# A change to a kernel

A Trainium2 kernel in raw Bass. Each change is traced through the code before it is run; then its result is given, and at the end why.

## The inputs

From the reference program:

~~~python
D_MODEL = 1024
BATCH = 1
SEQ = 1024
DEPTH = 1
CHUNK = 64
Q_BLOCK = 128
PLE_DIM = 256
DEEPNORM_ALPHA = (2 * DEPTH) ** 0.25
DEEPNORM_BETA = (8 * DEPTH) ** -0.25
LN_EPS = 1e-5
RMS_EPS = 1e-6
MIX_WIDTH = D_MODEL
HEAD_DIM = 64
POOL_WIDTH = MIX_WIDTH // 4
POOL_GROUPS = 4
POOL_GROUP_DIM = POOL_WIDTH // POOL_GROUPS
POOL_WINDOWS = (2, 4, 8, 16)
SSD_WIDTH = 3 * MIX_WIDTH // 8
SSD_HEADS = SSD_WIDTH // HEAD_DIM
SSD_GROUPS = 2
SSD_STATE = 128
SSD_CONV = 4
SSD_XBC_WIDTH = SSD_WIDTH + 2 * SSD_GROUPS * SSD_STATE
SB_WIDTH = MIX_WIDTH - POOL_WIDTH - SSD_WIDTH
SB_HEADS = SB_WIDTH // HEAD_DIM
COL_POOL = 0
COL_Z = COL_POOL + POOL_WIDTH
COL_XBC = COL_Z + SSD_WIDTH
COL_DT = COL_XBC + SSD_XBC_WIDTH
COL_Q = COL_DT + SSD_HEADS
COL_K = COL_Q + SB_WIDTH
COL_V = COL_K + SB_WIDTH
IN_COLS = COL_V + SB_WIDTH
D_FF = ((8 * D_MODEL // 3 + 255) // 256) * 256
FFN_CONV = 3
kernel_name = 'hybrid_pool_ssd_stickbreak_deepnorm_trunk'
_drawn_inputs = setup_inputs
def setup_inputs(seed: int = 0) -> dict:
    key = jax.random.key(seed)
    ks = jax.random.split(key, 26)
    def nrm(k, shape, scale):
        return jax.random.normal(k, shape, jnp.float32) * scale
    dt0 = jnp.exp(jax.random.uniform(ks[6], (DEPTH, SSD_HEADS), jnp.float32, np.log(1e-3), np.log(1e-1)))
    return {
        'x': nrm(ks[0], (BATCH, SEQ, D_MODEL), 1.0),
        'p': nrm(ks[1], (DEPTH, BATCH, SEQ, PLE_DIM), 1.0),
        'w_in': nrm(ks[2], (DEPTH, D_MODEL, IN_COLS), D_MODEL ** -0.5),
        'pool_w': nrm(ks[3], (DEPTH, POOL_GROUPS, POOL_GROUP_DIM, POOL_GROUP_DIM), POOL_GROUP_DIM ** -0.5),
        'pool_scale': 1.0 + nrm(ks[4], (DEPTH, POOL_WIDTH), 0.1),
        'ssd_conv_w': nrm(ks[5], (DEPTH, SSD_CONV, SSD_XBC_WIDTH), SSD_CONV ** -0.5),
        'ssd_conv_b': nrm(ks[7], (DEPTH, SSD_XBC_WIDTH), 0.01),
        'ssd_dt_bias': dt0 + jnp.log(-jnp.expm1(-dt0)),
        'ssd_a_log': jnp.log(jax.random.uniform(ks[8], (DEPTH, SSD_HEADS), jnp.float32, 1.0, 16.0)),
        'ssd_d': 1.0 + nrm(ks[9], (DEPTH, SSD_HEADS), 0.1),
        'ssd_norm_w': 1.0 + nrm(ks[10], (DEPTH, SSD_WIDTH), 0.05),
        'w_out': nrm(ks[11], (DEPTH, MIX_WIDTH, D_MODEL), MIX_WIDTH ** -0.5 * DEEPNORM_BETA),
        'ln1_g': 1.0 + nrm(ks[12], (DEPTH, D_MODEL), 0.05),
        'ln1_b': nrm(ks[13], (DEPTH, D_MODEL), 0.01),
        'ffn_w_up': nrm(ks[14], (DEPTH, D_MODEL, 2 * D_FF), D_MODEL ** -0.5),
        'ffn_conv_w': nrm(ks[15], (DEPTH, FFN_CONV, 2 * D_FF), FFN_CONV ** -0.5),
        'ffn_conv_b': nrm(ks[16], (DEPTH, 2 * D_FF), 0.01),
        'ffn_w_down': nrm(ks[17], (DEPTH, D_FF, D_MODEL), D_FF ** -0.5 * DEEPNORM_BETA),
        'ln2_g': 1.0 + nrm(ks[18], (DEPTH, D_MODEL), 0.05),
        'ln2_b': nrm(ks[19], (DEPTH, D_MODEL), 0.01),
        'ple_w_gate': nrm(ks[20], (DEPTH, D_MODEL, D_MODEL), D_MODEL ** -0.5),
        'ple_w_proj': nrm(ks[21], (DEPTH, PLE_DIM, D_MODEL), PLE_DIM ** -0.5 * DEEPNORM_BETA),
    }
def setup_inputs(seed=0):
    import zlib
    import numpy as np
    out = dict(_drawn_inputs(seed))
    spreads = {}
    factors = {'pool_scale': 2.836,
     'ssd_conv_b': 8.0,
     'ssd_d': 2.94,
     'ssd_norm_w': 3.986,
     'ln1_b': 5.434,
     'ffn_conv_b': 8.0,
     'ln2_b': 5.693}
    for name, (base, spread) in spreads.items():
        noise = np.random.default_rng([zlib.crc32(name.encode()), seed]).standard_normal(out[name].shape)
        drawn = base * np.exp(spread * noise) if base else spread * noise
        out[name] = __import__('jax').numpy.asarray(drawn.astype(out[name].dtype))
    for name, factor in factors.items():
        out[name] = (out[name] * factor).astype(out[name].dtype)
    return out
~~~

## The kernel

This version passes the check below. Parts that the changes do not touch are left out, as marked.

~~~python
from contextlib import ExitStack
import numpy as np
import concourse.bass as bass
from concourse import mybir
F32 = mybir.dt.float32
F32R = mybir.dt.float32r
I32 = mybir.dt.int32
SIGN = -2 ** 31
ALU = mybir.AluOpType
ACT = mybir.ActivationFunctionType
P = 128
D = 1024
S = 1024
HALF = 512
KT = D // P
MT = S // P
HEAD = 64
POOL_W = 256
SSD_W = 384
SSD_HEADS = 6
STATE = 128
CONV = 4
# ... lines 23 to 31 left out
SCALE = HEAD ** -0.5
PAIRS = 3
BIG = 3.0e38
NEG = -3.0e4
COL_Z = POOL_W
COL_XBC = COL_Z + SSD_W
COL_DT = COL_XBC + SSD_W + 4 * STATE
COL_Q = COL_DT + SSD_HEADS
# ... lines 40 to 46 stand in the diff
           "C": COL_XBC + SSD_W + 2 * STATE, "z": COL_Z, "p": 0}
TURNED = ["v0", "v1", "v2", "dt"]
UNITS = [("in", 0), ("in", 1)] + [("x", i) for i in range(KT)] + [("in", i) for i in range(2, len(IN_TILES))]
OUT_ORDER = [5, 6, 7, 0, 1, 3, 2, 4]
# ... lines 51 to 57 left out
UNIT = {u: n for n, u in enumerate(UNITS)}
RAWS = 2
RINGS = 3
RING_OF = {}
# ... lines 62 to 79 stand in the diff
    return n if n < UNIT[("x", 0)] else n - KT
def projection_plan():
    p = 0
    pro = []
# ... lines 84 to 90 left out
    by_step = []
    for g, window in enumerate(WINDOWS):
        pieces = []
        for i, name in enumerate(window):
# ... lines 95 to 114 stand in the diff
                used += cost[i]
                i += 1
            by_step.append(now)
        assert i == len(pieces)
    return pro, by_step
PROLOGUE, BY_STEP = projection_plan()
PLACE = {}
for _it in PROLOGUE + [x[0] for s in BY_STEP for x in s]:
    PLACE[(_it[1], _it[2]) if _it[0] != "turn" else ("turn%d" % _it[1], _it[2])] = _it[3]
DONE_AT = [[it for it, part, parts in s if part == parts - 1] for s in BY_STEP]
# ... lines 125 to 129 left out
SPLIT_AT = {}
for _r in range(5, len(IN_TILES)):
    SPLIT_AT.setdefault(STARTS[_r - 2] + 1, []).append(_r)
def evacuated_at(*names):
    return 1 + max(s for s, d in enumerate(DONE_AT) for it in d if it[:2] in names)
# ... lines 135 to 148 stand in the diff
def task_place(name):
    pairs = [t % 4 if t < TAIL else 2 + (t - TAIL) % 2 for t in range(len(TASKS))]
    t = TASKS.index(name)
    return pairs[t], pairs[:t].count(pairs[t])
# ... lines 153 to 159 left out
def build(nc, ctx, a, out):
    kb = 1024
    top = [2 * kb]
    def put(name, shape, dt=F32, at=None):
        size = -(-4 * int(np.prod(shape[1:])) // 32) * 32
        if at is None:
            at = top[0]
            top[0] += size
        assert at + size <= 229368, (name, at, size)
        return nc.alloc_sbuf_tensor_at(name, shape, dt, offset=at)
    def sem(name):
        return ctx.enter_context(nc.semaphore(name))
    raw = put("raw", [P, RAWS, D])
# ... lines 173 to 180 stand in the diff
    st = put("ln_stats", [P, MT, 16])
    x0 = top[0]
    xh = put("x_hi", [P, KT, S], F32R)
    xl = put("x_lo", [P, KT, S], F32R)
    mh = put("mix_hi", [P, KT, S], F32R, x0)
# ... lines 186 to 191 left out
    def over(name, shape, first, dt=F32, of=0):
        assert first + (4 * int(np.prod(shape[1:])) + of * kb) / (4 * kb) <= 28, name
        return put(name, shape, dt, slot0 + (4 * first + of) * kb)
    stage = over("x_stage", [P, KT, S], 0)
    ht = over("h_tiles", [P, len(H_TILES), S], 1)
    sets = [13, 7]
    qh = [over("q_hi%d" % i, [P, S], sets[i], F32R) for i in range(2)]
# ... lines 199 to 212 stand in the diff
    hs = over("states", [P, MT, SSD_W], 15)
    cb = over("cb", [P, 2, S], 18)
    wt = [over("decayed%d" % i, [P, 2, S], (20, 25)[i]) for i in range(2)]
    ce = [over("c_scaled%d" % i, [P, 2, S], (22, 13)[i]) for i in range(2)]
# ... lines 217 to 236 left out
    h2h = over("last_h_hi", [P, PER_CHUNK, S], 15, F32R)
    h2l = over("last_h_lo", [P, PER_CHUNK, S], 17, F32R)
    last_w = [[over("last_w%d%d" % (i, j), [P, D], s_, F32R) for j, s_ in enumerate(at)]
              for i, at in enumerate(((10, 23), (19, 20)))]
# ... lines 241 to 253 stand in the diff
    split_done = sem("split_done")
# ... lines 255 to 264 stand in the diff
    dt_v = sem("dt_v")
    dt_a = sem("dt_a")
    tap_done, conv_done, silu_done = sem("tap_done"), sem("conv_done"), sem("silu_done")
# ... lines 268 to 298 left out
    def wait_evacuated(eng, p):
        eng.wait_ge(p_free[p % 2], p // 2 + 1)
    def bank_of(p):
        return ps[:, p if p < 4 else p % 2, :]
    def unit_place(n, lo):
        kind, i = UNITS[n]
# ... lines 305 to 315 left out
    def wait_ring_free(eng, n, it=0):
        if n not in RING_OF or RING_OF[n] < RINGS:
            return
        kind, i = UNITS[BY_RING[RING_OF[n] - RINGS]]
        if kind == "in":
            eng.wait_ge(p_full, PLACE[(IN_TILES[i], 1)] + 1)
# ... lines 322 to 329 left out
    def hi(n, it=0):
# ... lines 331 to 335 left out
        nc.scalar.activation(unit_place(n, False), unit_raw(n), ACT.Copy).then_inc(hi_done, 1)
    def lo(n, it=0, eng=nc.vector):
# ... lines 338 to 346 left out
    def _(eng):
# ... lines 348 to 380 left out
        with eng.Fori(0, CHUNKS - 2) as it:
            for j in range(6):
# ... lines 383 to 385 left out
                src = a["u_up"][i + 4 * it] if kind == "up" else a["u_down"][i + 2 * it]
                eng.dma_start(raw[:, n % RAWS, :], src).then_inc(raw_in[n % RAWS], 16)
# ... lines 388 to 398 left out
    def _(eng):
        mm = nc.tensor.matmul
        def three(dst, w_hi, w_lo, x_hi, x_lo, first, last):
            mm(dst, w_hi, x_hi, start=first, stop=False)
            mm(dst, w_hi, x_lo, start=False, stop=False)
            return mm(dst, w_lo, x_hi, start=False, stop=last)
        def piece(it, part, parts):
            kind, name, h, p = it
            bank = bank_of(p)
            if part == 0 and p >= 4:
                wait_evacuated(eng, p - 2 if p >= 6 else p - 4)
            if kind == "tile":
# ... lines 411 to 415 left out
                for kt in range(part * KT // parts, (part + 1) * KT // parts):
                    c = slice(kt * P, (kt + 1) * P)
                    s_ = slice(h * HALF, (h + 1) * HALF)
                    if name == "dt":
                        mm(bank, wh[:, slot, c], xh[:, kt, s_], start=kt == 0, stop=False)
                        last = mm(bank, wh[:, slot, c], xl[:, kt, s_], start=False, stop=kt == KT - 1)
                    else:
                        last = three(bank, wh[:, slot, c], wl[:, slot, c], xh[:, kt, s_], xl[:, kt, s_],
                                     kt == 0, kt == KT - 1)
# ... lines 425 to 432 stand in the diff
                mm(bank[:, 0:DTN], table("tri_le"), sm[:, 5, :], start=True, stop=True)
                last = mm(bank[:, 64:64 + DTN], table("ones"), sm[:, 5, :], start=True, stop=True)
# ... lines 435 to 481 stand in the diff
            for kind, name, h, p in PROLOGUE[:4]:
                s_ = slice(h * HALF, (h + 1) * HALF)
                i = IN_TILES.index(name)
                last = three(bank_of(p), wh[:, i, c], wl[:, i, c], xh[:, kt, s_], xl[:, kt, s_],
                             kt == 0, kt == KT - 1)
                if kt == KT - 1:
                    last.then_inc(p_full, 1)
# ... lines 489 to 505 stand in the diff
            if before and name[:2] == "sp":
                eng.wait_ge(var_done, 1)
            elif before:
                eng.wait_ge(d_free[pair], before)
            return two(pair)
        def turn(dst, src):
            return nc.tensor.transpose(dst, src, table("ident"))
        def evacuated(name):
            pair, before = task_place(name)
            eng.wait_ge(d_free[pair], before + 1)
        def out_rows(m, kts):
# ... lines 517 to 521 left out
            for kt in kts:
# ... lines 523 to 525 left out
                elif kt < 5:
                    eng.wait_ge(ssd_split, (3, 2, 4).index(kt) + 1)
# ... lines 528 to 532 left out
        for name in TASKS:
# ... lines 534 to 558 left out
            dst = bank_pair(name)
# ... lines 560 to 628 left out
        def column_tile(item, slot, n, it=0, halves=(0, 1)):
# ... lines 630 to 672 left out
        def up(t, n, it=0):
# ... lines 674 to 690 left out
        def down(n, d, it=0):
            eng.wait_ge(split_done, n + 2 + 6 * it)
            eng.wait_ge(h_done, d // 8 + 2 + 2 * it)
            for k in range(16):
# ... lines 695 to 697 left out
                s_, c = slice(h * HALF, (h + 1) * HALF), slice(j * P, (j + 1) * P)
# ... lines 699 to 703 left out
        def last_down(n, d):
            def part(k, i):
                s_, c = slice(k // 8 * HALF, (k // 8 + 1) * HALF), slice(k % 8 * P, (k % 8 + 1) * P)
# ... lines 707 to 718 left out
            for k in range(16):
# ... lines 720 to 728 left out
                part(k, 3).then_inc(dn_full, 1)
# ... lines 730 to 732 left out
        def chunk(c, n, it=0):
# ... lines 734 to 747 left out
    def _(eng):
        act = nc.scalar.activation
        def evacuate(it):
            kind, name, h, p = it
            if kind == "sums" or (kind == "turn" and name == 3):
                return
            eng.wait_ge(p_full, p + 1)
# ... lines 755 to 782 stand in the diff
        hi(UNIT[("in", 3)])
# ... lines 784 to 808 stand in the diff
            if n in CONV_AT:
                j = CONV_AT.index(n)
                for hh_ in range(2):
                    wait_evacuated(eng, PLACE[(H_TILES[j], hh_)])
                if j:
                    eng.wait_ge(conv_done, j)
                act(cv[:, j, :], ht[:, j, :], ACT.Identity, scale=param("conv_w", 4 * j + 3),
                    bias=param("conv_b", j)).then_inc(tap_done, 1)
            if n == DT_AT + 1:
                eng.wait_ge(dt_v, 1)
                act(sm[:, 2, :], sm[:, 1, :], ACT.Exp).then_inc(dt_a, 1)
                eng.wait_ge(dt_a, 1)
                act(sm[:, 2, :], sm[:, 2, :], ACT.Ln, bias=1.0)
                act(sm[:, 4, :], param("a_log", 0, DTN), ACT.Exp).then_inc(dt_a, 1)
            if n == SUMS_AT:
# ... lines 824 to 835 stand in the diff
        meet(eng, 1)
        def task(name):
            eng.wait_ge(d_full, TASKS.index(name) + 1)
            pair = task_place(name)[0]
# ... lines 840 to 842 left out
        for g in range(2):
            src, free = task("bt%d" % g)
            act(bn[:, g, :, :].rearrange("p m n -> p (m n)"), src, ACT.Copy).then_inc(free, 1)
# ... lines 846 to 849 left out
        for g in range(2):
            src, free = task("cb%d" % g)
            act(cb[:, g, :], src, ACT.Copy).then_inc(free, 1)
        def exponents(h):
            eng.wait_ge(arg_done, h + 1)
            if h >= 4:
                eng.wait_ge(d_full, TASKS.index("yy0") + 1)
            elif h >= 2:
                eng.wait_ge(sb_split, 3)
                eng.wait_ge(d_full, TASKS.index("st3") + 1)
            act(wt[h // 2 % 2][:, h % 2, :], tmp[:, :], ACT.Exp).then_inc(wexp_done, 1)
            src, free = task("cu%d" % h)
            act(ce[h // 2 % 2][:, h % 2, :], src, ACT.Exp).then_inc(free, 1)
# ... lines 863 to 878 left out
        eng.wait_ge(d_full, TASKS.index("yy1") + 1)
        hi(UNIT[("out", 5)])
        hi(UNIT[("out", 6)])
        for k in range(2):
            src, free = task("po%d" % k)
            act(mh[:, k, :], src, ACT.Copy, scale=param("pool_scale", k)).then_inc(mixh, 1)
# ... lines 885 to 892 left out
        for k, unit in enumerate(OUT_ORDER[5:]):
# ... lines 894 to 896 left out
            act(mh[:, 2 + i, :], cv[:, i, :], ACT.Copy).then_inc(mixh, 1)
        def gain_bias(m):
            eng.wait_ge(t_full, m + 1)
            for kt in range(KT):
                last = act(acc[:, kt, m * P:(m + 1) * P], two(2 + m % 2)[:, kt * P:(kt + 1) * P], ACT.Identity,
                           scale=param("ln1_g", kt), bias=param("ln1_b", kt))
# ... lines 903 to 925 left out
        def tap(c, t, it=0):
# ... lines 927 to 935 left out
        def gate(c, i, it=0):
# ... lines 937 to 948 left out
        def chunk(c, n, it=0):
# ... lines 950 to 977 left out
        for h in range(2):
            eng.wait_ge(*((half_full, 1) if h == 0 else (u_full, LAST_UP + 1)))
            s_ = slice(h * HALF, (h + 1) * HALF)
            act(cf[:, 1, s_], two(LAST_UP % 2)[:, s_], ACT.Identity, scale=param("ff_w", 3 * (4 * c + 3) + 2),
                bias=param("ff_b", 4 * c + 3)).then_inc(half_tap, 1)
        for m in range(MT):
# ... lines 984 to 988 left out
            act(on[:, m % 4, :], two(m % 2), ACT.Identity, scale=st[:, m, 13:14],
                bias=st[:, m, 12:13]).then_inc(o_nrm, 1)
    @block.vector
    def _(eng):
        v = nc.vector
        chained = [0]
        def link(ins):
            chained[0] += 1
            ins.then_inc(dve_chain, 1)
            eng.wait_ge(dve_chain, chained[0])
        def evacuate(it):
            kind, name, h, p = it
            if kind == "sums":
                eng.wait_ge(p_full, p + 1)
                v.tensor_copy(sm[:, 6:8, :], ps[:, p % 2, 0:128].rearrange("p (k n) -> p k n", k=2)[:, :, 0:DTN]
                              ).then_inc(p_free[p % 2], 1)
                wait_evacuated(eng, p)
                v.tensor_tensor(sm[:, 8, :], sm[:, 7, :], sm[:, 6, :], ALU.subtract).then_inc(decay_done, 1)
            elif kind == "turn" and name == 3:
                eng.wait_ge(p_full, p + 1)
                f = slice(4 * h * SSD_HEADS, 4 * (h + 1) * SSD_HEADS)
                by_tile = lambda ap: ap.rearrange("p (m n) -> p m n", m=4)
                src = by_tile(ps[:, p % 2, :])
                link(v.tensor_tensor(by_tile(sm[:, 0, f]), src[:, :, 0:SSD_HEADS],
# ... lines 1013 to 1021 stand in the diff
        def split_dt(n):
            eng.wait_ge(hi_done, n + 1)
            second = lambda ap: ap.rearrange("p (k c) -> p k c", k=KT)[:, :, HEAD:HEAD + SSD_HEADS]
# ... lines 1025 to 1030 stand in the diff
        for it in PROLOGUE[:4]:
            evacuate(it)
        lo(UNIT[("in", 3)])
# ... lines 1034 to 1067 stand in the diff
                    split_dt(UNIT[("in", r)])
                else:
                    lo(UNIT[("in", r)])
            for j, at in enumerate(TAPS_AT):
                if n in at:
# ... lines 1073 to 1075 left out
                    ins = v.scalar_tensor_tensor(out=cv[:, j, b:], in0=ht[:, j, :S - b],
# ... lines 1077 to 1080 left out
                    else:
                        ins.then_inc(conv_done, 1)
            if n == DT_AT:
                wait_evacuated(eng, PLACE[("turn3", 1)])
                v.tensor_scalar(sm[:, 1, :].bitcast(I32), sm[:, 0, :].bitcast(I32), SIGN, None,
                                ALU.bitwise_or).then_inc(dt_v, 1)
            if n == DT_AT + 2:
# ... lines 1088 to 1090 left out
                v.scalar_tensor_tensor(out=sm[:, 5, :], in0=sm[:, 3, :], scalar=-1.0, in1=sm[:, 4, :],
                                       op0=ALU.mult, op1=ALU.mult).then_inc(dt_v, 1)
        meet(eng, 1)
        def task(name):
            eng.wait_ge(d_full, TASKS.index(name) + 1)
            pair = task_place(name)[0]
            return two(pair), d_free[pair]
        def evacuated(name):
            pair, before = task_place(name)
            eng.wait_ge(d_free[pair], before + 1)
        eng.wait_ge(dt_a, 4)
        for k in range(4):
            src, free = task("xt%d" % k)
            for c in range(2):
                ch = 2 * k + c
                ins = v.tensor_tensor(heads(xdt[:, ch, :]), heads(src[:, c * HALF:c * HALF + SSD_W]),
                                      per_head(3, ch), ALU.mult)
                (ins.then_inc(free, 1) if c else ins.then_inc(xdt_done, 1))
        def argument(h):
            src, _ = task("cu%d" % h)
            if h:
                eng.wait_ge(wexp_done, h)
            for c in range(MT):
                t = slice(c * P, (c + 1) * P)
                ins = v.scalar_tensor_tensor(out=tmp[:, t], in0=src[:, t],
                                             scalar=sm[:, 6, c * SSD_HEADS + h:c * SSD_HEADS + h + 1],
                                             in1=table("cap_le"), op0=ALU.subtract, op1=ALU.min)
            ins.then_inc(arg_done, 1)
        def decayed(h):
# ... lines 1120 to 1124 left out
            v.tensor_tensor(c_, c_, cv[:, 5 + g, :], ALU.mult).then_inc(wt_done, 1)
        def gated(i):
            src, free = task("yy%d" % i)
            eng.wait_ge(silu_done, 10)
            v.scalar_tensor_tensor(out=cv[:, i, :], in0=cv[:, i, :], scalar=param("ssd_d", i), in1=src,
                                   op0=ALU.mult, op1=ALU.add).then_inc(free, 1)
            evacuated("yy%d" % i)
            v.tensor_tensor(cv[:, i, :], cv[:, i, :], ht[:, 7 + i, :], ALU.mult).then_inc(hg_done, 1)
        for g in range(PAIRS):
            v.tensor_copy(mh[:, 5 + g, :], sb[:, g, :]).then_inc(mixh, 1)
        for k in range(4):
            src, free = task("st%d" % k)
            for c in range(2 if k < 3 else 1):
# ... lines 1138 to 1141 left out
                ins = v.tensor_tensor(hs[:, ch + 1, :], hs[:, ch + 1, :], src[:, c * HALF:c * HALF + SSD_W], ALU.add)
# ... lines 1143 to 1180 left out
        src, free = task("rm0")
# ... lines 1182 to 1244 left out
        def conv(c, t, it=0):
# ... lines 1246 to 1254 left out
        def product(c, i, it=0):
# ... lines 1256 to 1266 left out
        def add_down(c, it=0, by_half=False, ks=range(16)):
# ... lines 1268 to 1286 left out
        def chunk(c, n, it=0):
# ... lines 1288 to 1336 left out
        for m in range(MT):
# ... lines 1338 to 1345 left out
            v.scalar_tensor_tensor(out=st[:, m, 12:13], in0=st[:, m, 12:13], scalar=-1.0, in1=st[:, m, 13:14],
                                   op0=ALU.mult, op1=ALU.mult).then_inc(o_aff, 1)
# ... lines 1348 to 1350 left out
        v.tensor_tensor(on[:, m % 4, :], on[:, m % 4, :], lnb[:, :], ALU.add).then_inc(o_last, 1)
    @block.gpsimd
    def _(eng):
        g = nc.gpsimd
        chained = [0]
        def link(ins):
            chained[0] += 1
            ins.then_inc(pool_chain, 1)
            eng.wait_ge(pool_chain, chained[0])
        def doubled(dst, src, k, rows, done=None):
            link(g.tensor_copy(dst[rows, :k], src[rows, :k]))
            ins = g.tensor_tensor(dst[rows, k:], src[rows, k:], src[rows, :S - k], ALU.add)
            if done is None:
                link(ins)
            else:
                ins.then_inc(done, 1)
# ... lines 1367 to 1370 left out
        for ch in range(MT):
            if ch % 2:
                pair, before = task_place("xt%d" % (ch // 2))
                eng.wait_ge(d_free[pair], before + 1)
            else:
                eng.wait_ge(xdt_done, ch // 2 + 1)
            g.tensor_tensor(heads(xw[:, ch, :]), heads(xdt[:, ch, :]), per_head(8, ch),
                            ALU.mult).then_inc(xw_done, 1)
        every, upper = slice(0, P), slice(HEAD, P)
        def mean_and_rest(i):
            eng.wait_ge(pool_scaled, i + 1)
            link(g.tensor_tensor(pb[:, 0:16], pb[:, 0:16], table("pool_cnt")[:, 16 * i:16 * i + 16], ALU.mult))
            g.tensor_tensor(ht[:, 10 + i, :], pb[:, :], ht[:, 10 + i, :], ALU.subtract).then_inc(pooled, 1)
# ... lines 1384 to 1387 left out
        for k in range(PAIRS):
            eng.wait_ge(mixh, k + 1)
            g.tensor_tensor(ml[:, 5 + k, :], sb[:, k, :], mh[:, 5 + k, :].bitcast(F32),
                            ALU.subtract).then_inc(sb_split, 1)
# ... lines 1392 to 1400 left out
        for m in range(MT - 1):
            if m in GAIN_ON_VECTOR:
                eng.wait_ge(o_gain, GAIN_ON_VECTOR.index(m) + 1)
# ... lines 1404 to 1406 left out
            g.tensor_tensor(on[:, m % 4, :], on[:, m % 4, :], lnb[:, :], ALU.add).then_inc(o_bias, 1)
# ... lines 1408 to 1410 left out
def _tables():
    i, j = np.arange(P)[:, None], np.arange(P)[None, :]
    one = lambda c: np.broadcast_to(c, (P, P)).astype(np.float32)
    cnt = np.ones((P, P), np.float32)
    for tile in range(2):
# ... lines 1416 to 1424 stand in the diff
def _columns(v):
    return v.reshape(-1, P).T
def kernel(**inputs):
# ... lines 1428 to 1471 left out
~~~

## The check

Each version is built for the chip and then run in the instruction-level simulator with its race detector on. The run must end, and the outputs must be finite and agree with the reference within bounds. A version can fail by a data race, a semaphore race, a deadlock, NaN or inf, wrong values, a read of memory that it has not written, or a refusal by the build. The simulator fills memory that was never written with NaN and refuses most reads of bytes that still belong to an earlier tile.

## Change 1, to the kernel above

~~~diff
--- before.py
+++ after.py
@@ -40,7 +40,7 @@
 COL_K = COL_Q + 384
 COL_V = COL_K + 384
 H_TILES = ["x0", "x1", "x2", "B0", "B1", "C0", "C1", "z0", "z1", "z2", "p0", "p1"]
-WINDOWS = [["v1", "q1", "k1", "x0", "x1", "x2"], ["v2", "q2", "k2", "B0", "B1", "C0"],
+WINDOWS = [["x0", "v1", "q1", "k1", "x1", "x2"], ["B0", "v2", "q2", "k2", "B1", "C0"],
            ["dt", "C1", "z0", "z1", "z2", "p0", "p1"]]
 IN_TILES = ["v0", "q0", "k0"] + [t for w in WINDOWS for t in w]
 IN_COLS = {"q": COL_Q, "k": COL_K, "v": COL_V, "x": COL_XBC, "B": COL_XBC + SSD_W,
@@ -62,18 +62,21 @@
 for _n, _u in enumerate(UNITS):
     if _u[0] in ("in", "gate", "up", "down") and _n < len(UNITS) - 2:
         RING_OF[_n] = len(RING_OF)
-TABLES = ["ident", "ones", "tri_le", "mask_lt", "cap_lt", "cap_le", "neg_ge", "neg_lt",
+TABLES = ["ident", "ones", "tri_le", "cap_le", "cap_gt",
           "pool_cnt", "rms_0", "rms_1", "rms_2", "from_first", "from_last"]
-STEPS = [(g, qh, kb, hd) for g in range(PAIRS) for qh in range(2)
-         for kb in range(4 * qh + 3, -1, -1) for hd in range(2)]
-NSTEP = len(STEPS)
-PER_PAIR = NSTEP // PAIRS
-def first_col(n):
-    _, qh, kb, _ = STEPS[n]
-    return max(0, P * kb - HALF * qh)
-def on_diagonal(n):
-    _, qh, kb, _ = STEPS[n]
-    return kb >= 4 * qh
+Z_TICKS = (0, 3, 6, 14, 17, 20, 23, 25)
+BLOCK_TICK = {3: 6, 2: 17, 1: 23, 0: 27}
+PER_PAIR = 30
+NTICK = PAIRS * PER_PAIR
+Z_AT = {PER_PAIR * g + t: MT * g + i for g in range(PAIRS) for i, t in enumerate(Z_TICKS)}
+AV_TASKS = [(g, k, kb) for g in range(PAIRS) for k in (3, 2, 1, 0) for kb in range(2 * k + 1, -1, -1)]
+TASK_AT = {PER_PAIR * g + BLOCK_TICK[k] + 2 * k + 1 - kb: i for i, (g, k, kb) in enumerate(AV_TASKS)}
+TASKS_A_PAIR = len(AV_TASKS) // PAIRS
+LAG = 2
+def z_block(n):
+    return n // MT, MT - 1 - n % MT
+def weight_column(b):
+    return {7: 0, 6: 2048, 5: 3840, 4: 0, 3: 1280, 2: 2304, 1: 3072, 0: 3584}[b]
 def ple_item(kind, j):
     return (2 * j if j > 1 else j) + (0 if kind == "gate" else 1 if j > 1 else 2)
 def raw_place(n):
@@ -95,20 +98,22 @@
             for h in range(2):
                 it = ("tile", name, h, p)
                 p += 1
-                pieces += [(it, 0, 2), (it, 1, 2)]
+                pieces += [(it, part, 4) for part in range(4)]
             if name == "z2":
                 pieces.append((("sums", "sums", 0, p), 0, 1))
                 p += 1
-            if (name[0] == "q" and i == 1) or (name == "C1" and g == 2):
+            if (name[0] == "q" and i == 2) or (name == "C1" and g == 2):
                 for hh in range(2):
                     pieces.append((("turn", g + 1, hh, p), 0, 1))
                     p += 1
-        cost = [1 if it[0] == "sums" else 2 if it[0] == "turn" else 8 if it[1] == "dt" else 12
+        cost = [1 if it[0] == "sums" else 2 if it[0] == "turn" else 4 if it[1] == "dt" else 6
                 for it, _, _ in pieces]
+        share = [8 if PER_PAIR * g + s in TASK_AT or s in (3, 4, 5, 14) else 5 for s in range(PER_PAIR)]
         used, i = 0, 0
         for s in range(PER_PAIR):
             now = []
-            while i < len(pieces) and (used + cost[i] / 2 <= (s + 1) * sum(cost) / PER_PAIR or s == PER_PAIR - 1):
+            while i < len(pieces) and (used + cost[i] / 2 <= sum(share[:s + 1]) * sum(cost) / sum(share)
+                                       or s == PER_PAIR - 1):
                 if any(part == parts - 1 and it[3] == pieces[i][0][3] - 2 for it, part, parts in now):
                     break
                 now.append(pieces[i])
@@ -135,14 +140,14 @@
 CONV_AT, TAPS_AT = [], []
 for _name in H_TILES[:7]:
     CONV_AT.append(max([evacuated_at(("tile", _name)) + 1] + [t[-1] + 1 for t in TAPS_AT[-1:]]))
-    TAPS_AT.append([s for s in range(CONV_AT[-1] + 1, NSTEP) if s not in SPLIT_AT][:CONV - 1])
+    TAPS_AT.append([s for s in range(CONV_AT[-1] + 1, NTICK) if s not in SPLIT_AT][:CONV - 1])
 DT_AT = evacuated_at(("turn", 3)) + 1
 SUMS_AT = 2 + next(s for s, d in enumerate(DONE_AT) if any(it[0] == "sums" for it in d))
 GAIN_ON_VECTOR = (3, 5, 6, 7)
 LAST_UP = 2 * KT + 4 * CHUNKS - 1
 BY_RING = {r: n for n, r in RING_OF.items()}
-QK_ORDER = [(it[1], it[2]) for it in PROLOGUE + [i for d in DONE_AT for i in d]
-            if it[0] == "tile" and it[1][0] in "qk"]
+HI_ORDER = [(it[0], it[1], it[2]) for it in PROLOGUE + [i for d in DONE_AT for i in d]
+            if (it[0] == "tile" and it[1][0] in "qk") or (it[0] == "turn" and it[1] < PAIRS)]
 TASKS = ["xt0", "xt1", "bt0", "bt1", "xt2", "xt3", "st0", "st1", "st2", "st3", "cb0", "cb1", "cu0", "cu1",
          "cu2", "cu3", "yy0", "cu4", "cu5", "yy1", "po0", "po1", "yy2", "rm0", "sp0", "sp2"]
 TAIL = TASKS.index("rm0")
@@ -173,8 +178,8 @@
     wh = put("w_hi", [P, RINGS, D], F32R)
     wl = put("w_lo", [P, RINGS, D], F32R)
     tab = put("tables", [P, len(TABLES), P])
-    neg_ge = put("neg_ge_r", [P, P], F32R)
-    neg_lt = put("neg_lt_r", [P, P], F32R)
+    ul = put("weights_t_lo", [P, HALF], F32R)
+    zero = put("zero", [P, 1])
     pool_w = put("pool_w", [P, 2, P])
     par = put("params", [P, N_PARAMS])
     sm = put("small", [P, 10, DTN])
@@ -199,14 +204,12 @@
     ql = [over("q_lo%d" % i, [P, S], sets[i] + 1, F32R) for i in range(2)]
     kh = [over("k_hi%d" % i, [P, S], sets[i] + 2, F32R) for i in range(2)]
     kl = [over("k_lo%d" % i, [P, S], sets[i] + 3, F32R) for i in range(2)]
-    vn = [over("v_nat%d" % i, [P, MT, P], sets[i] + 4) for i in range(2)]
-    vt = over("v_t", [P, S], 12)
-    zs = over("z_scaled", [P, 3, HALF], 18)
-    sph = over("sp_hi", [P, 3, HALF], 18, F32R, 6)
-    spl = over("sp_lo", [P, 3, HALF], 18, F32R, 12)
-    na = over("abs_z", [P, 2, HALF], 18, F32, 18)
-    u = over("weights", [P, 2, HALF], 18, F32, 22)
-    sp = over("softplus", [P, HALF], 18, F32, 26)
+    vh = [over("v_hi%d" % i, [P, MT, P], sets[i] + 4, F32R) for i in range(2)]
+    vl = [over("v_lo%d" % i, [P, MT, P], sets[i] + 5, F32R) for i in range(2)]
+    vt = [over("v_t%d" % i, [P, S], sets[i] + 5) for i in range(2)]
+    dtt = over("dt_t", [P, S], sets[1] + 3)
+    wts = over("weights", [P, 5376], 19)
+    uh = over("weights_t_hi", [P, HALF], 19, F32R, 21)
     sb = over("sb_out", [P, PAIRS, S], 25)
     cv = over("conv", [P, 7, S], 0)
     bn = over("b_natural", [P, 2, MT, P], 13)
@@ -241,13 +244,17 @@
     ps = ctx.enter_context(nc.psum_tensor("ps", [P, 8, HALF], F32))
     def two(i):
         return ps[:, 2 * i:2 * i + 2, :].rearrange("p b n -> p (b n)")
+    def scores(hd):
+        return two(1 + hd)
+    def weights(hd, b):
+        c = weight_column(b) + hd * (b + 1) * P
+        return wts[:, c:c + (b + 1) * P]
     def table(name):
         return tab[:, TABLES.index(name), :]
     def param(name, i=0, n=1):
         c = PARAMS[name] + i
         return par[:, c:c + n]
     const_in = sem("const_in")
-    const_r = sem("const_r")
     x_raw = [sem("x_raw%d" % i) for i in range(KT)]
     raw_in = [sem("raw_in%d" % i) for i in range(RAWS)]
     hi_done = sem("hi_done")
@@ -255,10 +262,9 @@
     barrier = sem("barrier")
     p_full = sem("p_full")
     p_free = [sem("p_free%d" % i) for i in range(2)]
-    qk_hi = sem("qk_hi")
-    z_full, zs_done = sem("z_full"), sem("zs_done")
-    e_done, l_done, lo_done = sem("e_done"), sem("l_done"), sem("lo_done")
-    tri_full, u_done, w_done, av_done = sem("tri_full"), sem("u_done"), sem("w_done"), sem("av_done")
+    qkv_hi = sem("qkv_hi")
+    z_full, z_masked, beta_done, w_done = sem("z_full"), sem("z_masked"), sem("beta_done"), sem("w_done")
+    wt_full, wt_hi, wt_lo, av_done = sem("wt_full"), sem("wt_hi"), sem("wt_lo"), sem("av_done")
     o_out = sem("o_out")
     dve_chain = sem("dve_chain")
     pool_chain = sem("pool_chain")
@@ -425,8 +431,9 @@
             elif kind == "turn":
                 for hh_ in range(2):
                     wait_evacuated(eng, PLACE[(TURNED[name], hh_)])
+                src = dtt if TURNED[name] == "dt" else vt[name % 2]
                 for j in range(4):
-                    last = nc.tensor.transpose(bank[:, j * P:(j + 1) * P], vt[:, (4 * h + j) * P:(4 * h + j + 1) * P],
+                    last = nc.tensor.transpose(bank[:, j * P:(j + 1) * P], src[:, (4 * h + j) * P:(4 * h + j + 1) * P],
                                                table("ident"))
             else:
                 eng.wait_ge(dt_v, 2)
@@ -435,47 +442,48 @@
             if part == parts - 1:
                 last.then_inc(p_full, 1)
         def z_scores(n):
-            g, q_half, key, hd = STEPS[n]
-            if n % PER_PAIR == 0:
+            g, b = z_block(n)
+            if b == MT - 1:
                 for name in ("q%d" % g, "k%d" % g):
                     for h in range(2):
                         wait_evacuated(eng, PLACE[(name, h)])
-            if n >= 2:
-                eng.wait_ge(zs_done, n - 1)
-            r = slice(HEAD * hd, HEAD * hd + HEAD)
-            kc = slice(key * P, (key + 1) * P)
-            c0 = first_col(n)
-            qc = slice(q_half * HALF + c0, (q_half + 1) * HALF)
-            s_ = g % 2
-            three(ps[:, 2 + n % 2, c0:], kh[s_][r, kc], kl[s_][r, kc], qh[s_][r, qc], ql[s_][r, qc],
-                  True, True).then_inc(z_full, 1)
-        def suffix(n):
-            hd, c0 = STEPS[n][3], first_col(n)
-            first = STEPS[n][2] == 4 * STEPS[n][1] + 3
-            eng.wait_ge(lo_done, n + 1)
-            dst = ps[:, 4 + hd, c0:]
-            mm(dst, neg_ge[:, :], sph[:, n % 3, c0:], start=first, stop=False, skip_group_check=True)
-            mm(dst, neg_ge[:, :], spl[:, n % 3, c0:], start=False, stop=True,
-               skip_group_check=True).then_inc(tri_full, 1)
-        def rest_and_values(n):
-            g, q_half, key, hd = STEPS[n]
-            c0 = first_col(n)
-            eng.wait_ge(u_done, n + 1)
-            if key:
-                dst = ps[:, 4 + hd, c0:]
-                mm(dst, neg_lt[:, :], sph[:, n % 3, c0:], start=False, stop=False, skip_group_check=True)
-                mm(dst, neg_lt[:, :], spl[:, n % 3, c0:], start=False, stop=True, skip_group_check=True)
-            first = key == 4 * q_half + 3
-            o = 2 * g + q_half
-            if first and o >= 2:
-                eng.wait_ge(o_out, o - 1)
-            if first and q_half == 0:
+            if n:
+                eng.wait_ge(w_done, 2 * n)
+            s_, qc = g % 2, slice(b * P, (b + 1) * P)
+            for c0 in range(0, (b + 1) * P, HALF):
+                kc = slice(c0, min(c0 + HALF, (b + 1) * P))
+                for i, (q_, k_) in enumerate(((qh, kh), (qh, kl), (ql, kh))):
+                    for hd in range(2):
+                        r = slice(HEAD * hd, HEAD * hd + HEAD)
+                        last = mm(ps[:, 2 + 2 * hd + c0 // HALF, 0:kc.stop - c0], q_[s_][r, qc], k_[s_][r, kc],
+                                  start=i == 0, stop=i == 2)
+            last.then_inc(z_full, 1)
+        def turn_weights(i):
+            g, k, kb = AV_TASKS[i]
+            eng.wait_ge(w_done, 2 * (MT * g + MT - 2 * k))
+            if i:
+                eng.wait_ge(wt_lo, i)
+            for hd in range(2):
+                for j in range(2):
+                    if 2 * k + j >= kb:
+                        last = nc.tensor.transpose(ps[:, 6, (2 * hd + j) * P:(2 * hd + j + 1) * P],
+                                                   weights(hd, 2 * k + j)[:, kb * P:(kb + 1) * P], table("ident"))
+            last.then_inc(wt_full, 1)
+        def values(i):
+            g, k, kb = AV_TASKS[i]
+            eng.wait_ge(wt_lo, i + 1)
+            first = kb == 2 * k + 1
+            if first and i:
+                eng.wait_ge(o_out, 4 * g + 3 - k)
+            if first and k == 3:
                 for h in range(2):
                     wait_evacuated(eng, PLACE[("turn%d" % g, h)])
-            eng.wait_ge(w_done, n + 1)
-            r = slice(HEAD * hd, HEAD * hd + HEAD)
-            mm(ps[r, 6 + o % 2, c0:], vn[g % 2][:, key, r], u[:, n % 2, c0:], start=first, stop=True,
-               skip_group_check=True).then_inc(av_done, 1)
+            for hd in range(2):
+                c = slice(2 * hd * P + (P if first else 0), (2 * hd + 2) * P)
+                for j, (v_, u_) in enumerate(((vh, uh), (vh, ul), (vl, uh))):
+                    last = mm(ps[:, 7, c], v_[g % 2][:, kb, :], u_[:, c], start=first and hd == 0 and j == 0, stop=True,
+                              skip_group_check=True)
+            last.then_inc(av_done, 1)
         for kt in range(KT):
             eng.wait_ge(split_done, UNIT[("x", kt)] + 1)
             c = slice(kt * P, (kt + 1) * P)
@@ -489,17 +497,16 @@
         for it in PROLOGUE[4:]:
             if it[0] == "turn":
                 eng.wait_ge(const_in, 48)
-                eng.wait_ge(const_r, 1)
             piece(it, 0, 1)
-        for n in range(-2, NSTEP):
-            if n >= 0:
-                suffix(n)
-            if n + 2 < NSTEP:
-                z_scores(n + 2)
-            for pc in (BY_STEP[0] if n == -1 else BY_STEP[n] if n > 0 else []):
+        for t in range(NTICK + LAG):
+            if t in Z_AT:
+                z_scores(Z_AT[t])
+            if t - 1 in TASK_AT:
+                values(TASK_AT[t - 1])
+            if t in TASK_AT:
+                turn_weights(TASK_AT[t])
+            for pc in (BY_STEP[t] if t < NTICK else []):
                 piece(*pc)
-            if n >= 0:
-                rest_and_values(n)
         meet(eng, 1)
         def bank_pair(name):
             pair, before = task_place(name)
@@ -755,28 +762,28 @@
             bank = bank_of(p)
             s_ = slice(h * HALF, (h + 1) * HALF)
             if kind == "turn":
-                act(vn[name % 2][:, 4 * h:4 * h + 4, :].rearrange("p m n -> p (m n)"), bank,
-                    ACT.Copy).then_inc(p_free[p % 2], 1)
+                act(vh[name % 2][:, 4 * h:4 * h + 4, :].rearrange("p m n -> p (m n)"), bank,
+                    ACT.Copy).then_inc(qkv_hi, 1)
             elif name in H_TILES:
-                if name == "p1":
+                if name == "z2":
                     for hh_ in range(2):
                         wait_evacuated(eng, PLACE[("turn3", hh_)])
+                if name in ("p0", "p1"):
+                    eng.wait_ge(av_done, 2 * TASKS_A_PAIR)
                 act(ht[:, H_TILES.index(name), s_], bank, ACT.Copy).then_inc(p_free[p % 2], 1)
             elif name in TURNED:
                 g = TURNED.index(name)
-                if g:
-                    for hh_ in range(2):
-                        wait_evacuated(eng, PLACE[("turn%d" % (g - 1), hh_)])
-                act(vt[:, s_], bank, ACT.Copy).then_inc(p_free[p % 2], 1)
+                if name == "v2":
+                    eng.wait_ge(av_done, TASKS_A_PAIR)
+                dst = dtt if name == "dt" else vt[g % 2]
+                act(dst[:, s_], bank, ACT.Copy).then_inc(p_free[p % 2], 1)
             else:
                 g = int(name[1])
-                act((qh if name[0] == "q" else kh)[g % 2][:, s_], bank, ACT.Copy).then_inc(qk_hi, 1)
+                act((qh if name[0] == "q" else kh)[g % 2][:, s_], bank, ACT.Copy).then_inc(qkv_hi, 1)
         for n in range(UNIT[("in", 2)]):
             hi(n)
         eng.wait_ge(const_in, 48)
-        act(neg_ge[:, :], table("neg_ge"), ACT.Copy)
-        act(neg_lt[:, :], table("neg_lt"), ACT.Copy).then_inc(const_r, 1)
-        nc.scalar.preload_act_table_set("natural_log_exp_and_others")
+        nc.scalar.preload_act_table(ACT.Sigmoid)
         hi(UNIT[("in", 2)])
         for it in PROLOGUE[:4]:
             evacuate(it)
@@ -784,25 +791,35 @@
         hi(UNIT[("in", 4)])
         for it in PROLOGUE[4:]:
             evacuate(it)
-        for n in range(-2, NSTEP + 1):
-            if 0 <= n + 1 < NSTEP:
-                k, c0 = n + 1, first_col(n + 1)
-                eng.wait_ge(zs_done, k + 1)
-                act(na[:, k % 2, c0:], na[:, k % 2, c0:], ACT.Exp, scale=-1.0).then_inc(e_done, 1)
-                eng.wait_ge(e_done, k + 1)
-                act(na[:, k % 2, c0:], na[:, k % 2, c0:], ACT.Ln, bias=1.0).then_inc(l_done, 1)
-            if 0 <= n < NSTEP:
-                c0 = first_col(n)
-                eng.wait_ge(u_done, n + 1)
-                act(u[:, n % 2, c0:], u[:, n % 2, c0:], ACT.Exp).then_inc(w_done, 1)
-            if 0 <= n + 2 < NSTEP:
-                k, c0 = n + 2, first_col(n + 2)
-                eng.wait_ge(z_full, k + 1)
-                if k >= 3:
-                    eng.wait_ge(u_done, k - 2)
-                act(zs[:, k % 3, c0:], ps[:, 2 + k % 2, c0:], ACT.Copy, scale=SCALE)
-                act(na[:, k % 2, c0:], ps[:, 2 + k % 2, c0:], ACT.Abs, scale=SCALE).then_inc(zs_done, 1)
-            for it in (DONE_AT[n - 1] if 1 <= n <= NSTEP else []):
+        def sticks(n, hd):
+            _, b = z_block(n)
+            keys = (b + 1) * P
+            z = scores(hd)[:, 0:keys]
+            if hd == 0:
+                eng.wait_ge(z_masked, n + 1)
+            act(weights(hd, b), z, ACT.Sigmoid, scale=SCALE)
+            act(z, z, ACT.Sigmoid, scale=-SCALE).then_inc(beta_done, 1)
+        def outputs(g, k):
+            eng.wait_ge(av_done, TASKS_A_PAIR * g + sum(2 * j + 2 for j in range(k, 4)))
+            q = slice(2 * k * P, (2 * k + 2) * P)
+            act(sb[0:HEAD, g, q], ps[0:HEAD, 7, 0:2 * P], ACT.Copy)
+            act(sb[HEAD:P, g, q], ps[HEAD:P, 7, 2 * P:4 * P], ACT.Copy).then_inc(o_out, 1)
+        for n in range(NTICK + LAG):
+            if n in TASK_AT:
+                i = TASK_AT[n]
+                c0 = 0 if AV_TASKS[i][2] < 2 * AV_TASKS[i][1] + 1 else P
+                pair = lambda ap: ap.rearrange("p (h n) -> p h n", h=2)[:, :, c0:]
+                eng.wait_ge(wt_full, i + 1)
+                act(pair(uh[:, :]), pair(ps[:, 6, :]), ACT.Copy).then_inc(wt_hi, 1)
+            if n - 1 in TASK_AT and AV_TASKS[TASK_AT[n - 1]][2] == 0:
+                outputs(*AV_TASKS[TASK_AT[n - 1]][:2])
+            if n in Z_AT:
+                sticks(Z_AT[n], 0)
+                if z_block(Z_AT[n])[1] < 4:
+                    sticks(Z_AT[n], 1)
+            elif n - 1 in Z_AT and z_block(Z_AT[n - 1])[1] >= 4:
+                sticks(Z_AT[n - 1], 1)
+            for it in (DONE_AT[n - 1] if 1 <= n <= NTICK else []):
                 evacuate(it)
             for r in SPLIT_AT.get(n, []):
                 hi(UNIT[("in", r)])
@@ -824,12 +841,7 @@
                 eng.wait_ge(decay_done, 1)
                 act(sm[:, 8, :], sm[:, 8, :], ACT.Exp).then_inc(dt_a, 1)
                 act(sm[:, 9, :], sm[:, 7, :], ACT.Exp).then_inc(dt_a, 1)
-            if n >= 1 and STEPS[n - 1][2] == 0 and STEPS[n - 1][3] == 1:
-                g, q_half = STEPS[n - 1][:2]
-                eng.wait_ge(av_done, n)
-                act(sb[:, g, q_half * HALF:(q_half + 1) * HALF], ps[:, 6 + q_half, :],
-                    ACT.Copy).then_inc(o_out, 1)
-            if n == NSTEP - 1:
+            if n == NTICK + LAG - 1:
                 eng.wait_ge(conv_done, 7)
                 for j in range(3):
                     act(cv[:, j, :], cv[:, j, :], ACT.Silu).then_inc(silu_done, 1)
@@ -1013,9 +1025,15 @@
                                      by_tile(param("dt_bias", 4 * h * SSD_HEADS, 4 * SSD_HEADS)), ALU.add))
                 v.tensor_tensor(by_tile(sm[:, 0, f]), by_tile(sm[:, 0, f]), src[:, :, HEAD:HEAD + SSD_HEADS],
                                 ALU.add).then_inc(p_free[p % 2], 1)
+            elif kind == "turn":
+                eng.wait_ge(qkv_hi, HI_ORDER.index((kind, name, h)) + 1)
+                blocks = slice(4 * h, 4 * h + 4)
+                v.tensor_tensor(vl[name % 2][:, blocks, :].rearrange("p m n -> p (m n)"), bank_of(p),
+                                vh[name % 2][:, blocks, :].rearrange("p m n -> p (m n)").bitcast(F32),
+                                ALU.subtract).then_inc(p_free[p % 2], 1)
             elif kind == "tile" and name[0] in "qk":
                 g, s_ = int(name[1]), slice(h * HALF, (h + 1) * HALF)
-                eng.wait_ge(qk_hi, QK_ORDER.index((name, h)) + 1)
+                eng.wait_ge(qkv_hi, HI_ORDER.index((kind, name, h)) + 1)
                 hi_, lo_ = (qh, ql) if name[0] == "q" else (kh, kl)
                 v.tensor_tensor(lo_[g % 2][:, s_], bank_of(p), hi_[g % 2][:, s_].bitcast(F32),
                                 ALU.subtract).then_inc(p_free[p % 2], 1)
@@ -1025,6 +1043,7 @@
             h_, l_ = unit_place(n, False), unit_place(n, True)
             link(v.tensor_tensor(l_, unit_raw(n), h_.bitcast(F32), ALU.subtract))
             v.tensor_copy(second(h_), second(l_).bitcast(F32)).then_inc(split_done, 1)
+        link(v.memset(zero[:, :], 0.0))
         for n in range(UNIT[("in", 2)] + 1):
             lo(n)
         eng.wait_ge(const_in, 48)
@@ -1034,34 +1053,37 @@
         lo(UNIT[("in", 4)])
         for it in PROLOGUE[4:]:
             evacuate(it)
-        for n in range(-2, NSTEP + 1):
-            if 0 <= n < NSTEP:
-                c0, hd = first_col(n), STEPS[n][3]
-                eng.wait_ge(tri_full, n + 1)
-                if n >= 2:
-                    eng.wait_ge(av_done, n - 1)
-                ins = v.tensor_tensor(u[:, n % 2, c0:], zs[:, n % 3, c0:], ps[:, 4 + hd, c0:], ALU.add)
-                if on_diagonal(n):
-                    link(ins)
-                    d = u[:, n % 2, c0:c0 + P]
-                    ins = v.tensor_tensor(d, d, table("cap_lt"), ALU.min)
-                ins.then_inc(u_done, 1)
-            if 0 <= n + 1 < NSTEP:
-                k, c0 = n + 1, first_col(n + 1)
-                eng.wait_ge(l_done, k + 1)
-                if k:
-                    eng.wait_ge(lo_done, k)
-                link(v.scalar_tensor_tensor(out=sp[:, c0:], in0=zs[:, k % 3, c0:], scalar=0.0,
-                                            in1=na[:, k % 2, c0:], op0=ALU.max, op1=ALU.add))
-                if on_diagonal(k):
-                    d = sp[:, c0:c0 + P]
-                    link(v.tensor_tensor(d, d, table("mask_lt"), ALU.mult))
-                if k >= 3:
-                    eng.wait_ge(av_done, k - 2)
-                link(v.tensor_copy(sph[:, k % 3, c0:], sp[:, c0:]))
-                v.tensor_tensor(spl[:, k % 3, c0:], sp[:, c0:], sph[:, k % 3, c0:].bitcast(F32),
-                                ALU.subtract).then_inc(lo_done, 1)
-            for it in (DONE_AT[n - 1] if 1 <= n <= NSTEP else []):
+        def remains(n, hd):
+            _, b = z_block(n)
+            keys = (b + 1) * P
+            z = scores(hd)[:, 0:keys]
+            eng.wait_ge(beta_done, 2 * n + hd + 1)
+            link(v.tensor_tensor_scan(z[:, ::-1], z[:, ::-1], zero[:, 0:1].broadcast_to([P, keys]), 1.0,
+                                      ALU.mult, ALU.add))
+            w = weights(hd, b)[:, 0:keys - 1]
+            v.tensor_tensor(w, w, z[:, 1:keys], ALU.mult).then_inc(w_done, 1)
+        for n in range(NTICK + LAG):
+            if n in Z_AT:
+                b = z_block(Z_AT[n])[1]
+                eng.wait_ge(z_full, Z_AT[n] + 1)
+                c0 = b % 4 * P
+                z = ps[:, 2 + b // 4:5 + b // 4:2, c0:c0 + P]
+                v.tensor_tensor(z, z, table("cap_gt").unsqueeze(1).broadcast_to([P, 2, P]),
+                                ALU.min).then_inc(z_masked, 1)
+            if n in TASK_AT:
+                i = TASK_AT[n]
+                c0 = 0 if AV_TASKS[i][2] < 2 * AV_TASKS[i][1] + 1 else P
+                pair = lambda ap: ap.rearrange("p (h n) -> p h n", h=2)[:, :, c0:]
+                eng.wait_ge(wt_hi, i + 1)
+                v.tensor_tensor(pair(ul[:, :]), pair(ps[:, 6, :]), pair(uh[:, :]).bitcast(F32),
+                                ALU.subtract).then_inc(wt_lo, 1)
+            if n - 1 in Z_AT:
+                remains(Z_AT[n - 1], 0)
+                if z_block(Z_AT[n - 1])[1] < 4:
+                    remains(Z_AT[n - 1], 1)
+            elif n - 2 in Z_AT and z_block(Z_AT[n - 2])[1] >= 4:
+                remains(Z_AT[n - 2], 1)
+            for it in (DONE_AT[n - 1] if 1 <= n <= NTICK else []):
                 evacuate(it)
             for r in SPLIT_AT.get(n, []):
                 if IN_TILES[r] == "dt":
@@ -1416,9 +1438,8 @@
         for half in range(2):
             w = (2, 4, 8, 16)[2 * tile + half]
             cnt[HEAD * half:HEAD * half + HEAD, 16 * tile:16 * tile + 16] = w / np.minimum(np.arange(16) + 1, w)
-    t = {"ident": one(i == j), "ones": one(i >= 0), "tri_le": one(i <= j), "mask_lt": one(i < j),
-         "cap_lt": np.where(i < j, BIG, NEG), "cap_le": np.where(i <= j, BIG, NEG),
-         "neg_ge": -one(i >= j), "neg_lt": -one(i < j),
+    t = {"ident": one(i == j), "ones": one(i >= 0), "tri_le": one(i <= j),
+         "cap_le": np.where(i <= j, BIG, NEG), "cap_gt": np.where(i > j, BIG, NEG / SCALE),
          "rms_0": one(j < HEAD), "rms_1": one((i < HEAD) == (j < HEAD)), "rms_2": one(j >= HEAD),
          "from_first": one(i == 0), "from_last": one(i == P - 1), "pool_cnt": cnt}
     return np.concatenate([t[k].astype(np.float32) for k in TABLES], axis=1)
~~~

### Trace

1. The diff, in order.
- `WINDOWS`: x0 and B0 go first. `TABLES`: four names out, `cap_gt` in. `STEPS` gives way to ticks (`Z_AT`, `TASK_AT`, `weight_column`).
- Projection pieces become quarters with a `share` per tick; the turn follows index 2. `HI_ORDER` replaces `QK_ORDER`.
- SBUF: `ul`, `zero`, `vh`, `vl`, `vt[2]`, `dtt`, `wts`, `uh`.
- PSUM: scores in banks 2-5, transposed weights in 6, outputs in 7.
- Semaphores: `qkv_hi`, `z_masked`, `beta_done`, `w_done`, `wt_full`, `wt_hi`, `wt_lo`, with `av_done` and `o_out` recounted; `const_r` goes.
- PE, ACT and DVE loops rewritten; turn evacuation split between ACT and DVE; sigmoid replaces exp/ln; host tables changed.

2. Space. Tables go from 14 to 11 (-1536 bytes), the two rounded tables leave (-1024), `ul` adds 2048 and `zero` 32: net -480. `wts` takes 5376*4 = 21504 bytes, exactly 21 KiB from slot 19; `uh` follows at +21 KiB for 2 KiB and ends at slot 24.75, below `sb` at 25.

3. Tick map. Blocks 7..0 of a pair get scores at 0,3,6,14,17,20,23,25. AV tasks: k=3 at 6..13, k=2 at 17..22, k=1 at 23..26, k=0 at 27,28. That is 20 tasks, matching `TASKS_A_PAIR`. Last task is tick 88, its `values` and `outputs` 89, inside `range(92)`.

4. Can score banks be overwritten early? `z_scores(n)` waits `w_done >= 2n`, and each block increments it twice. n=1 waits 2: remains(7,·) run at DVE ticks 1 and 2, before tick 3. n=3 (tick 14) waits 6, met at tick 8. n=4 (tick 17) waits 8, met at 15 and 16. n=7 (tick 25) waits 14, met at 24. n=8 (tick 30) waits 16, met at 26. No wait points forward.

5. Within a block. DVE masks banks 3,5 for b>=4 (`2 + b // 4:5 + b // 4:2` = 3:6:2) and 2,4 otherwise, after `z_full`. ACT waits `z_masked >= n+1`, then two sigmoids, the second in place with `beta_done`. DVE waits 2n+hd+1. When ACT handles head 1 in banks 4,5, DVE works on head 0 in 2,3, so banks differ. The in-place sigmoid overwrites what the preceding ACT instruction read. That is a write after a read on a strict FIFO, with no value passed forward; the Trainium skill's stale case under "VectorE: DVE Perf Modes" is read-after-write. Some doubt stays about the detector, but nothing stale can be consumed. The scan-to-multiply dependency is a true RAW and is closed by `link`.

6. Weight columns. b=7 holds 0-2048, 6 holds 2048-3840, 5 holds 3840-5376, 4 holds 0-1280, 3 holds 1280-2304, 2 holds 2304-3072, 1 holds 3072-3584, 0 holds 3584-3840. Does block 4 destroy block 7 before its transposes? ACT at tick 13 waited `wt_full >= 8`, the last k=3 transpose; sticks(4) come at 14. Block 7 of the next pair (tick 30) follows the last k=0 transpose at 28. For k=3 the transposes wait `w_done >= 2*(8g+2)`, blocks 7 and 6; for k=0, 16(g+1). All readers are covered.

7. Bank 6 and `uh`/`ul`. Transposes of task i wait `wt_lo >= i`, so both readers are finished. ACT overwrites `uh` after `wt_full >= i+1`; `values(i-1)` is issued before `turn_weights(i)`, and PE matmuls complete in program order. DVE writes `ul` after `wt_hi`, so it inherits that. Closed.

8. Accumulation in bank 7. First task of k=3 (kb=7): columns 128-256 for head 0 with start at j=0, clearing the bank's bits over all 128 output partitions; head 1's 384-512 then overwrite clear bits. At kb=6, columns 0-128 and 256-384 still have clear bits and overwrite, while the others add. This matches the PSUM page's one-clear-per-bank idiom. The next first task waits `o_out`: g=0,k=2 waits 1; g=1,k=3 waits 4. `outputs` waits 8,14,18,20 plus 20g. Right.

9. Arithmetic. Partition is the query and column the key; `cap_gt` keeps i>j. Masked scores are at most -240000, times 0.125 is -30000: sigmoid 0 and complement 1, both finite. The reversed scan starts at 1.0 and gives the product of complements from j on; weight j is multiplied by the product from j+1. The last column keeps its own sigmoid, which is right with an empty product; it is masked for every query. The `zero` operand is memset and linked. The scan has one PSUM input and one SBUF input, legal for VectorE.

10. `vt[i]` shares a slot with `vl[i]`. Does DVE's low part destroy unturned data? Turn h=0 reads columns 0-512 and its `vl` blocks 0..3 fill those same 512; turn h=1 still reads 512-1024. DVE waits `qkv_hi`, behind ACT's `p_full`. Disjoint and ordered. v2 into set 0 waits `av_done >= 20`, so pair 0's `vh`/`vl` readers are done.

11. Other overlays. `ht` C1 is slot 7 (q_hi1), z0 8, z1 9, z2 10 (`dtt`, k_lo1), p0 11 (v_hi1), p1 12 (v_lo1, v_t1). Window 2 starts at tick 60, and ACT saw `z_masked` for pair 1's last block at tick 55, covering 7..10. z2 also waits for turn3; p0 and p1 wait `av_done >= 40`, reached at tick 59. Low parts of q2/k2 on DVE come after pair 0's `z_full`.

12. Evacuation. `HI_ORDER` lists q, k and turns 0..2 in the order ACT evacuates them; DVE waits that index plus one and alone increments `p_free` for those. A p+2 increment requires p evacuated, so no foreign increment meets a wait.

13. Piece schedule. 24 ticks have share 8 and 6 have 5: 222. Window 2 costs 32+288+1+4 = 325, so the last tick takes about 7. The break rule catches p-2 finishing in the same tick; the last half tile does not trigger it. Pieces of tick t need evacuations by ACT/DVE at tick t, which require only PE work issued before the pieces. Splits land at `STARTS[r-2]+1`, with about five ticks per tile. No cycle. The STARTS lines are left out, but the visible use stays ahead.

14. API. Negative slicing, `unsqueeze` and `preload_act_table` cannot be confirmed from the printed lines; the operands themselves are legal.

15. Forecast. No ordering gap was found. The riskiest new access is block 4's write over block 7's weights, closed by ACT's `wt_full` wait at tick 13. Residual risk lies in the in-place sigmoid and the reversed scan. The version is expected to pass.

Verdict before the run: it passes the check (chance of passing: 75 in 100).

### Result

The version passed the check.

## Why change 1 passed

A near version deadlocked:

~~~text
DeadlockException: Deadlock detected!
simulate(): machine quiescent with 52 timeline(s) still parked — deadlock:
  core 0 I-1175: parked on SemWait { wait: SyncWait { sync_type: semaphore, id: 121, ant_name: Some("w_done"), wait_mode: sem_ge_imm, wait_value: Some(16), wait_reg: None }, receive_overhead_ns: 29 }
  core 0 I-172: parked on SemWait { wait: SyncWait { sync_type: semaphore, id: 112, ant_name: Some("split_done"), wait_mode: sem_ge_imm, wait_value: Some(20), wait_reg: None }, receive_overhead_ns: 0 }
[cut]
~~~

From that version to this one:

~~~diff
--- before.py
+++ after.py
@@ -65,6 +65,6 @@
 TABLES = ["ident", "ones", "tri_le", "cap_le", "cap_gt",
           "pool_cnt", "rms_0", "rms_1", "rms_2", "from_first", "from_last"]
-Z_TICKS = (0, 3, 6, 14, 17, 23, 25, 29)
-BLOCK_TICK = {3: 6, 2: 17, 1: 25, 0: 31}
+Z_TICKS = (0, 3, 6, 14, 17, 20, 23, 25)
+BLOCK_TICK = {3: 6, 2: 17, 1: 23, 0: 27}
 PER_PAIR = 30
 NTICK = PAIRS * PER_PAIR
@@ -73,5 +73,5 @@
 TASK_AT = {PER_PAIR * g + BLOCK_TICK[k] + 2 * k + 1 - kb: i for i, (g, k, kb) in enumerate(AV_TASKS)}
 TASKS_A_PAIR = len(AV_TASKS) // PAIRS
-LAG = 4
+LAG = 2
 def z_block(n):
     return n // MT, MT - 1 - n % MT
@@ -812,4 +812,6 @@
                 eng.wait_ge(wt_full, i + 1)
                 act(pair(uh[:, :]), pair(ps[:, 6, :]), ACT.Copy).then_inc(wt_hi, 1)
+            if n - 1 in TASK_AT and AV_TASKS[TASK_AT[n - 1]][2] == 0:
+                outputs(*AV_TASKS[TASK_AT[n - 1]][:2])
             if n in Z_AT:
                 sticks(Z_AT[n], 0)
@@ -818,6 +820,4 @@
             elif n - 1 in Z_AT and z_block(Z_AT[n - 1])[1] >= 4:
                 sticks(Z_AT[n - 1], 1)
-            if n - 2 in TASK_AT and AV_TASKS[TASK_AT[n - 2]][2] == 0:
-                outputs(*AV_TASKS[TASK_AT[n - 2]][:2])
             for it in (DONE_AT[n - 1] if 1 <= n <= NTICK else []):
                 evacuate(it)
~~~

In the near version the tightest place is the turn from one pair to the next. On PE, `z_scores(8)` waits `w_done` >= 16. On DVE, each tick first waits `z_full` for a block placed there and only afterwards runs `remains` for the block of the tick before.

In the near version block 0 sat at tick 29 and the next pair's block 7 at tick 30. DVE reached tick 30 with `w_done` at 14 and waited `z_full` >= 9. PE could not give it, since it waited for the 16 that `remains(7, 0)` and `remains(7, 1)` would supply later in that same DVE tick. The message shows exactly this wait, for `w_done` >= 16. The timeline at `split_done` 20 is likely a consequence, though its engine is not named.

`Z_TICKS = (0, 3, 6, 14, 17, 20, 23, 25)` ends at 25, so DVE runs both `remains` at tick 26. Elsewhere blocks with b >= 4 get at least three ticks and the others at least two. This rule comes from the code's issue order and waits.

The new `BLOCK_TICK` packs groups tightly, so `outputs` at `n - 1` is needed too. At tick 24 `values` waits `o_out`; ACT issues that `outputs` at tick 23. Left at `n - 2`, ACT would first wait for the transpose that PE issues after those values (not run).

On a chip. No chip run of this version is shown, and a pass in the simulator leaves that open.

The trace in hindsight. The forecast was right. Step 4 decided it: it recounts `w_done` for the waits at ticks 3, 14, 17, 25 and 30, and its "n=8 (tick 30) waits 16, met at 26" is the margin that the near version lacked. It leaves out that DVE waits `z_full` before `remains` in one tick, which is why a one-tick gap deadlocks. Step 8 recounts the `o_out` values but not the tick at which ACT issues `outputs`, the other tight place. Step 15 ranks block 4's write over block 7 first, while the near run broke on tick spacing. Step 13 rests on left-out `STARTS` lines. The result settles, for the checker only, the doubts in steps 5 and 14 on the in-place sigmoid and the builder calls.

To carry over. When work is placed by a tick table across engines, check at every pair boundary that each engine issues the increments a wait needs in an earlier tick than its own next wait on the blocked engine. Recheck the position of every evacuation inside the tick when groups are packed closer.
